# A change to a kernel

A Trainium2 kernel in raw Bass. Each change is traced through the code before it is run; then its result is given, and at the end why.

## The inputs

From the reference program:

~~~python
D_MODEL = 1024
BATCH = 1
SEQ = 512
DEPTH = 1
MEM_TOKENS = 256
D_FF = 2816
NORM_EPS = 1e-6
GDN_HEADS = 4
GDN_HEAD_DIM = 128
GDN_WIDTH = GDN_HEADS * GDN_HEAD_DIM
GDN_CONV = 4
GDN_CHUNK = 64
MOBA_HEADS = 4
MOBA_HEAD_DIM = 64
MOBA_WIDTH = MOBA_HEADS * MOBA_HEAD_DIM
MOBA_BLOCK = 256
MOBA_TOPK = 3
MOBA_Q_BLOCK = 128
MEM_HEADS = 4
MEM_HEAD_DIM = 64
MEM_WIDTH = MEM_HEADS * MEM_HEAD_DIM
D_MIX = GDN_WIDTH + MOBA_WIDTH + MEM_WIDTH
IN_SPLITS = (GDN_WIDTH, GDN_WIDTH, GDN_WIDTH, GDN_WIDTH, GDN_HEADS, GDN_HEADS,
             MOBA_WIDTH, MOBA_WIDTH, MOBA_WIDTH, MEM_WIDTH)
kernel_name = "hymba_gdn_moba_macaron_layer"
_drawn_inputs = setup_inputs
def setup_inputs(seed: int = 0) -> dict:
    key = jax.random.key(seed)
    ks = jax.random.split(key, 24)
    f32 = jnp.float32
    L = DEPTH
    d_in = sum(IN_SPLITS)
    def dense(k, fan_in, fan_out):
        return jax.random.normal(k, (L, fan_in, fan_out), f32) * fan_in ** -0.5
    def gain(k, n):
        return 1.0 + 0.02 * jax.random.normal(k, (L, n), f32)
    dt = jnp.exp(jax.random.uniform(ks[8], (L, GDN_HEADS), f32, math.log(1e-3), math.log(1e-1)))
    return {
        "x": jax.random.normal(ks[0], (BATCH, SEQ, D_MODEL), f32),
        "mem": jax.random.normal(ks[1], (BATCH, MEM_TOKENS, D_MODEL), f32),
        "ffn1_norm": gain(ks[2], D_MODEL),
        "ffn1_w_gate": dense(ks[3], D_MODEL, D_FF),
        "ffn1_w_up": dense(ks[4], D_MODEL, D_FF),
        "ffn1_w_down": dense(ks[5], D_FF, D_MODEL),
        "mix_norm": gain(ks[6], D_MODEL),
        "w_in": dense(ks[7], D_MODEL, d_in),
        "gdn_conv_w": jax.random.normal(ks[9], (L, GDN_CONV, 3 * GDN_WIDTH), f32) * GDN_CONV ** -0.5,
        "gdn_a_log": jnp.log(jax.random.uniform(ks[10], (L, GDN_HEADS), f32, 1.0, 16.0)),
        "gdn_dt_bias": dt + jnp.log(-jnp.expm1(-dt)),
        "gdn_out_norm": gain(ks[11], GDN_HEAD_DIM),
        "moba_q_norm": gain(ks[12], MOBA_HEAD_DIM),
        "moba_k_norm": gain(ks[13], MOBA_HEAD_DIM),
        "mem_norm": gain(ks[14], D_MODEL),
        "w_mem_kv": dense(ks[15], D_MODEL, 2 * MEM_WIDTH),
        "mem_q_norm": gain(ks[16], MEM_HEAD_DIM),
        "mem_k_norm": gain(ks[17], MEM_HEAD_DIM),
        "w_out": dense(ks[18], D_MIX, D_MODEL),
        "ffn2_norm": gain(ks[19], D_MODEL),
        "ffn2_w_gate": dense(ks[20], D_MODEL, D_FF),
        "ffn2_w_up": dense(ks[21], D_MODEL, D_FF),
        "ffn2_w_down": dense(ks[22], D_FF, D_MODEL),
    }
def setup_inputs(seed=0):
    import zlib
    import numpy as np
    out = dict(_drawn_inputs(seed))
    spreads = {}
    factors = {'ffn1_norm': 5.773,
     'mix_norm': 4.022,
     'gdn_out_norm': 20.352,
     'moba_q_norm': 196.241,
     'moba_k_norm': 144.86,
     'mem_norm': 32.981,
     'mem_q_norm': 27.458,
     'mem_k_norm': 33.616,
     'ffn2_norm': 34.517}
    for name, (base, spread) in spreads.items():
        noise = np.random.default_rng([zlib.crc32(name.encode()), seed]).standard_normal(out[name].shape)
        drawn = base * np.exp(spread * noise) if base else spread * noise
        out[name] = __import__('jax').numpy.asarray(drawn.astype(out[name].dtype))
    for name, factor in factors.items():
        out[name] = (out[name] * factor).astype(out[name].dtype)
    return out
~~~

## The kernel

This version passes the check below. Parts that the changes do not touch are left out, as marked.

~~~python
from contextlib import ExitStack
import concourse.bass as bass
from concourse import mybir
F32 = mybir.dt.float32
F32R = mybir.dt.float32r
ALU = mybir.AluOpType
ACT = mybir.ActivationFunctionType
AX = mybir.AxisListType
P = 128
T = 512
NC_ = T // P
D = 1024
KD = D // P
M = 256
MC = M // P
FG = 2816 // 256
H = 4
DH = 64
EPS = 1e-6
SCALE = DH ** -0.5
LEVELS = 7
SLOPES = [2.0 ** (-8.0 * (h + 1) / H) for h in range(H)]
U_MEM = 2
PIECES = [0, 1, 2, 4, 6, 8]
NP = len(PIECES) - 1
ENDS = [PIECES.index(4) - 1, NP - 1]
PAIR = 512
U_IN = 10
MV = 256 + 8
U_OUT = U_IN + 12
U_FFN = [0, U_OUT + 4]
U_SECOND = [4, U_FFN[1] + 2]
RAW = 2
RING = 3
EARLY = 4
HALF = T // 2
K2 = KD // 2
PIECE = 512
SLOTS = RING * 4
CLASSIC = (3, 2)
FAST = tuple(FG - n for n in CLASSIC)
UNITS = U_SECOND[1] + 3 * (CLASSIC[1] - 1)
BODY = 18
POOLED = 14
USED = BODY * FAST[0] + 3
LAST_DOWN = tuple(BODY * n + 4 for n in FAST)
LATE = tuple((0, n - 1) for n in FAST)
F0 = FAST[0]
(T_B11, T_1, T_3, T_2, T_B21, T_B22, T_4) = range(7)
C_ID, C_UP, C_ONE, C_NEG, C_LEV = 0, P, 2 * P, 3 * P, 4 * P
C_IDC = C_LEV + (LEVELS - 1) * DH
C_REL = C_IDC + DH
C_SEL = C_REL + T
C_BLK = C_SEL + 2
C_PICK = C_BLK + 4
C_N = C_PICK + 12
S_G1, S_GM, S_G2, S_GMEM = 0, KD, 2 * KD, 3 * KD
S_CONV = 4 * KD
S_OG = S_CONV + 12 * 4
S_MQ, S_MK, S_CQ, S_CK = S_OG + 1, S_OG + 2, S_OG + 3, S_OG + 4
S_ALOG = S_OG + 5
S_DT = S_ALOG + H
S_N = S_DT + H
def build(nc, stream, fast_stream, x_in, mem_in, ab_in, small_in, const_in, out):
    with ExitStack() as ctx:
        arena_bytes = 208 * 1024
        arena = ctx.enter_context(nc.sbuf_tensor("arena", [P, (arena_bytes - 600) // 4], F32))
        base = (nc.sbuf_base - arena_bytes + 600 + 255) // 256 * 256
        cursor = [base]
        def place(name, shape, dt=F32, at=None):
            size = 4
            for n in shape[1:]:
                size *= n
            if at is None:
                at = cursor[0]
                cursor[0] += (size + 31) // 32 * 32
            return nc.alloc_sbuf_tensor_at(name, shape, dt, offset=at), at, at + (size + 31) // 32 * 32
        def operand(name, at):
            hi, _, low_at = place(f"{name}_hi", [P, K2, HALF], F32R, at=at)
            lo, _, _ = place(f"{name}_lo", [P, K2, HALF], F32R, at=low_at)
            total, _, _ = place(f"{name}_sum", [P, K2, HALF], at=low_at)
            return hi, lo, total
        def sem(name):
            return ctx.enter_context(nc.semaphore(name))
        x, _, _ = place("x", [P, KD, T])
        ahi, a_hi0, _ = place("ahi", [P, KD, T], F32R)
        alo, a_lo0, _ = place("alo", [P, KD, T], F32R)
        raw, _, _ = place("raw", [P, RAW, 2048])
        whi, whi_at, _ = place("whi", [P, RING, 2048], F32R)
        wlo, wlo_at, _ = place("wlo", [P, RING, 2048], F32R)
        rbc, _, _ = place("rbc", [P, T])
        cst, _, _ = place("cst", [P, C_N])
        small, _, _ = place("small", [P, S_N])
        rtm, _, _ = place("rtm", [P, 3, NC_])
        rmem, _, _ = place("rmem", [P, 2, MC])
        msq_, _, _ = place("stat_mean", [P, 48])
        root, _, _ = place("stat_root", [P, 48])
        newt, _, _ = place("stat_newton", [P, 48])
        inv0, _, _ = place("stat_inv", [P, 48])
        rqk, _, _ = place("rqk", [P, 8, NC_])
        ratt, _, _ = place("ratt", [P, 6, NC_, 2])
        rmk, _, _ = place("rmk", [P, MC, H])
        gain_qk, _, _ = place("gain_qk", [P, 2])
        gates, _, _ = place("gates", [P, 16, 16])
        picks, _, _ = place("picks", [P, 4], F32R)
        columns_, columns_at, _ = place("columns", [P, P])
        column_parts, _, _ = place("column_parts", [P, 2, 16], F32R, at=columns_at + 64 * 4)
        factor_parts, _, _ = place("factor_parts", [P, 2, 32], F32R, at=columns_at)
        rowmax, _, _ = place("rowmax", [P, 4])
        negmax, _, _ = place("negmax", [P, 4])
        rowsum, _, _ = place("rowsum", [P, 4])
        rowinv, _, _ = place("rowinv", [P, 4])
        cursor[0] = (cursor[0] + 255) // 256 * 256
        mid = cursor[0]
        qkv, _, _ = place("qkv", [P, 12, T])
        z, z_at, _ = place("z", [P, H, T])
        mq, _, _ = place("mq", [P, 2, T])
        mk, _, _ = place("mk", [P, 2, T])
        cq, cq_at, _ = place("cq", [P, 2, T])
        mv, _, _ = place("mv", [P, NC_, M])
        ck, _, _ = place("ck", [P, 2, M])
        cv, _, _ = place("cv", [P, MC, M])
        kt, kt_at, _ = place("kt", [P, NC_, H, P])
        pt, pt_at, _ = place("pt", [P, NC_, H, P])
        xt, xt_at, _ = place("xt", [P, NC_, H, P])
        dec, dec_at, _ = place("dec", [P, H, P])
        at_, at_at, _ = place("at", [P, 2, H, P])
        abr, _, _ = place("abr", [P, MV], at=dec_at)
        abhi, _, nxt = place("abhi", [P, MV], F32R, at=at_at)
        ablo, _, _ = place("ablo", [P, MV], F32R, at=nxt)
        _, spare, _ = place("spare", [P, T])
        top = cursor[0]
        assert top <= base + arena_bytes - 600, (top, base + arena_bytes)
        cin, _, nxt = place("cin", [P, 2, T + 4], at=kt_at)
        sqk, _, _ = place("sqk", [P, 4, T], at=xt_at)
        sqa, _, _ = place("sqa", [P, 4, T], at=z_at)
        blocks_, _, _ = place("blocks", [P, 2 * H, P], F32R, at=xt_at)
        blocks = blocks_[:, :, DH:P]
        pairs_pick, _, _ = place("pairs_pick", [P, 8, DH], F32R, at=z_at + 3 * T * 4)
        one = T * 4
        two = 2 * one
        slot = (U_OUT - 1) % RING * 2048 * 4
        bm, xn = ([place(f"{n}{pair}", [P, 2, H, DH], at=(kt_at + two, whi_at + slot)[pair] + i * one)[0]
                   for pair in range(2)] for i, n in enumerate(("bm", "xn")))
        ty = [place(f"ty{pair}", [P, 2, T], at=(pt_at + two, whi_at + slot + two)[pair])[0] for pair in range(2)]
        mem_prob = [place(f"mem_prob{i}", [P, M], at=(spare if i < 2 else xt_at + two + one) + i % 2 * M * 4)[0]
                    for i in range(4)]
        mem_ptr, _, _ = place("mem_ptr", [P, 2, MC, P], at=xt_at + two)
        decs = [dec, dec, dec, place("dec3", [P, H, P], at=whi_at + slot + two)[0]]
        prob = [place(f"prob{i}", [P, T], at=a_hi0 + i * one)[0] for i in range(4)]
        ptr = [place(f"ptr{i}", [P, 2, NC_, P], at=wlo_at + slot + i * two)[0] for i in range(2)]
        rsb, _, nxt = place("rsb", [P, H, P], at=a_lo0)
        vsb, _, nxt = place("vsb", [P, H, P], at=nxt)
        state, _, _ = place("state", [P, 2, H, P], at=nxt)
        gbuf, _, nxt = place("gbuf", [P, 2, T], at=mid)
        raw_gate, _, _ = place("raw_gate", [P, 2048], at=nxt)
        hhi, _, nxt = place("hhi", [P, 4, T], F32R, at=nxt)
        hlo, _, nxt2 = place("hlo", [P, 4, T], F32R, at=nxt)
        sqx, _, _ = place("sqx", [P, KD, T], at=z_at)
        memx, _, nxt = place("memx", [P, KD, M], at=kt_at)
        memhi, _, nxt = place("memhi", [P, KD, M], F32R, at=nxt)
        memlo, _, nxt = place("memlo", [P, KD, M], F32R, at=nxt)
        memsq, _, _ = place("memsq", [P, KD, M], at=cq_at)
        warm, _, _ = place("warm", [P, P], F32R, at=mid)
        msum, _, _ = place("msum", [P, M], at=at_at + 3 * M * 4)
        p6_at = nxt2
        mksq, _, nxt2 = place("mksq", [P, 2, M], at=nxt2)
        ck_rows, _, _ = place("ck_rows", [P, MC, M], at=spare)
        assert nxt2 <= z_at
        ahi2, _, _ = place("ahi2", [P, KD, T], F32R, at=kt_at)
        alo2, _, _ = place("alo2", [P, KD, T], F32R, at=z_at)
        sqx2, _, nxt2 = place("sqx2", [P, KD, T], at=mid + 2 * T * 4)
        sum_hi, sum_lo, ones_r = ([place(f"sum{s}_{i}", [P, T], F32R, at=end - (KD - i) * T * 4)[0]
                                   for s, end in ((0, z_at + KD * T * 4), (2, nxt2))] for i in (1, 2, 7))
        x_hi, x_lo, x_sq = (ahi, ahi, ahi2), (alo, alo, alo2), (sqx, sqx, sqx2)
        p6, _, nxt2 = place("p6", [P, 2, HALF], at=p6_at)
        u2, _, nxt2 = place("u2", [P, 2, HALF], at=nxt2)
        assert nxt2 <= z_at
        EIGHT = 2 * K2 * HALF * 4
        t_at = [[z_at, z_at + EIGHT, z_at + 2 * EIGHT, a_hi0, a_hi0 + EIGHT, a_lo0, a_lo0 + EIGHT],
                [a_lo0, a_lo0 + EIGHT, cq_at, kt_at, kt_at + EIGHT, z_at, z_at + EIGHT]]
        tt = [[operand(f"t{j}_ffn{f}", t_at[f][j]) for j in range(7)] for f in range(2)]
        xn_at = [kt_at, a_hi0]
        x_norm = [place(f"xn_ffn{f}", [P, KD, T], at=xn_at[f])[0] for f in range(2)]
        raw_down = [place(f"raw_down{f}", [P, 2048], at=(kt_at + EIGHT, dec_at)[f])[0] for f in range(2)]
        sums = [[place(f"sums{f}_{g}", [P, 2048], at=(xt_at, xn_at[f])[g])[0] for g in range(2)] for f in range(2)]
        assert nxt <= top
        psum = [ctx.enter_context(nc.psum_tensor(f"bank{i}", [P, T], F32)) for i in range(8)]
        ident, upper = cst[:, C_ID:C_ID + P], cst[:, C_UP:C_UP + P]
        ones, negmask = cst[:, C_ONE:C_ONE + P], cst[:, C_NEG:C_NEG + P]
        headsel = cst[:, C_SEL:C_SEL + 2]
        def level(l):
            return cst[:, C_LEV + l * DH:C_LEV + (l + 1) * DH]
        def over_heads(ap):
            return ap.unsqueeze(1).broadcast_to([P, H, DH])
        def heads(bank):
            return psum[bank][:, :].rearrange("p (h t) -> p h t", h=H)
        def pairs_of(bank):
            return psum[bank][:, :].rearrange("p (j h t) -> p j h t", j=2, h=H)
        half = (slice(0, DH), slice(DH, P))
        def turned(q, r):
            return slice(P * q + DH * r, P * q + DH * r + DH)
        def product(q, r):
            return slice(M + P * r + DH * q, M + P * r + DH * q + DH)
        def y_out(j, q):
            return slice(P * j + DH * q, P * j + DH * q + DH)
        def s_out(j, q):
            return slice(M + P * j + DH * q, M + P * j + DH * q + DH)
        def step(bank):
            return psum[bank][:, M:T].rearrange("p (j q t) -> p j q t", j=2, q=2)
        def col(c):
            return small[:, c:c + 1]
        def places(pos, n):
            while n:
                at = (PIECE // 128 + pos) % SLOTS
                m = min(n, SLOTS - at)
                yield at * PIECE, m * PIECE
                pos, n = pos + m, n - m
        def down_at(f, i):
            return BODY * i + (14 if i in LATE[f] else 8)
        def piece_at(f, i, q):
            return BODY * i + (q if q < 8 or i in LATE[f] else q + 4)
        def before_last(f):
            return U_SECOND[f] + 3 * (CLASSIC[f] - 2) + 1
        def in_ring(parts, at, n):
            return parts[:].rearrange("p s n -> p (s n)")[:, at:at + n]
        def raw_unit(u):
            return raw_gate[:] if u == EARLY else raw[:, u % RAW, :]
        def raw_of(f, g):
            return raw_down[f][:] if g == 2 else raw[:, (g + UNITS * f) % RAW, :]
        def x_block(f, j, l):
            return x_norm[f][:, K2 * j:K2 * (j + 1), HALF * l:HALF * (l + 1)]
        def t_source(f, j):
            return {T_B11: x_block(f, 0, 0), T_1: tt[f][T_1][2][:], T_3: x_block(f, 0, 1), T_2: tt[f][T_2][2][:],
                    T_B21: x_block(f, 1, 0), T_4: tt[f][T_4][2][:], T_B22: x_block(f, 1, 1)}[j]
        def quarters(tiles, b, i):
            q = tiles[:, 2 * b:2 * b + 2, :].rearrange("p a (l t) -> p (a l) t", l=2)
            return q[:, 0::3, :] if i == 0 else q[:, 1:3, :]
        def two(i):
            return gbuf[:, i, :].rearrange("p (l t) -> p l t", l=2)
        (G_A, G_B, G_NEG, G_EXP, G_LN, G_G, G_EB, G_BETA, G_GC, G_GL, G_GT, G_EG, G_EGL, G_ET,
         G_RKB, G_SR) = range(16)
        G_GK = G_EXP
        G_IRK, G_LB = G_NEG, G_SR
        def gate(n, m=1):
            return gates[:, n:n + m, :]
        def gate_hc(n):
            return gates[:, n, :].rearrange("p (h c) -> p h c", h=H)
        def gcol(n, h, c):
            return gates[:, n, h * NC_ + c:h * NC_ + c + 1]
        cst_in, tables_in, small_sem, out_done = (sem(n) for n in ("cst_in", "tables_in", "small_sem", "out_done"))
        gate_out = sem("gate_out")
        mem_sems = [sem(f"mem_in{i}") for i in range(2)]
        w0_in = [sem(f"w0_in{i}") for i in range(NP - 2)]
        half_in = [sem(f"half_in{i}") for i in range(2)]
        warm_ready = sem("warm_ready")
        piece_hi, piece_lo = sem("piece_hi"), sem("piece_lo")
        gain_ready, cv_raw = sem("gain_ready"), sem("cv_raw")
        x_sem = [sem(f"x_in{i}") for i in range(NP)]
        raw_in = [sem(f"raw_in{i}") for i in range(RAW)]
        w_hi, w_lo, w_used = sem("w_hi"), sem("w_lo"), sem("w_used")
        fast_in = [sem(f"fast_in{g}") for g in range(3)]
        xn_ready, t_sum, t_hi, t_lo, t2_lo = (sem(n) for n in ("xn_ready", "t_sum", "t_hi", "t_lo", "t2_lo"))
        s_ready, f_hi, f_lo, f_down_lo, f_used = (
            sem(n) for n in ("s_ready", "f_hi", "f_lo", "f_down_lo", "f_used"))
# ... lines 266 to 340 left out
        def _(sp):
# ... lines 342 to 366 left out
            def fast(f, i, g):
                n = (3 * F0 + 1) * f + 3 * i + g
                sp.dma_start(raw_of(f, g), fast_stream[n:n + 1, :, :].rearrange("o p n -> (o p) n")
                             ).then_inc(fast_in[g], 16)
            def ffn_units(f):
                for i in range(FAST[f]):
                    for g in range(2):
                        if i == 0:
                            sp.wait_ge(w_lo, before_last(f) + 1 + g)
                        else:
                            sp.wait_ge(f_lo, POOLED * (F0 * f + i - 1) + (11, 14)[g])
                        fast(f, i, g)
                    if i > 0:
                        sp.wait_ge(f_down_lo, (F0 + 1) * f + i)
# ... lines 381 to 384 left out
                sp.wait_ge(f_down_lo, (F0 + 1) * f + FAST[f])
                n = (3 * F0 + 1) * f + 3 * FAST[f]
# ... lines 387 to 392 left out
            for u in range(U_IN, UNITS):
                if u < U_IN + RAW:
                    sp.wait_ge(f_lo, POOLED * (F0 - 1) + (11, 14)[u % RAW])
# ... lines 396 to 408 left out
        def _(pool):
# ... lines 410 to 419 left out
            def piece_low(f, i, q):
# ... lines 421 to 425 left out
                pool.wait_ge(f_hi, (BODY * F0 + 4) * f + pos + 1)
                for ring_at, n in places(pos, 1):
                    nc.gpsimd.tensor_tensor(in_ring(wlo, ring_at, n), whole[:, PIECE * at:PIECE * (at + 1)],
                                            in_ring(whi, ring_at, n).bitcast(F32), ALU.subtract).then_inc(f_lo, 1)
            def ffn_low(f):
                for i in range(FAST[f]):
                    for q in range(POOLED):
# ... lines 433 to 438 left out
            def last_down_low(f):
                pool.wait_ge(f_hi, (BODY * F0 + 4) * f + LAST_DOWN[f])
# ... lines 441 to 484 left out
        def _(act):
            A = nc.scalar
            A.dma_start(small[:], small_in).then_inc(small_sem, 16)
            def weight_hi(u):
                act.wait_ge(raw_in[u % RAW], u // RAW * 16 + 16)
                if u == U_IN:
                    act.wait_ge(f_used, BODY * (F0 - 1) + 11)
# ... lines 492 to 578 left out
            def pieces_high(f, i, q, n):
                if i == FAST[f]:
                    pos = LAST_DOWN[f]
                    g, src, at = 2, "raw", 0
                    act.wait_ge(fast_in[2], 16 * ((F0 + 1) * f + FAST[f] + 1))
                else:
# ... lines 585 to 588 left out
                    if src == "raw":
                        act.wait_ge(fast_in[g], 16 * ((F0 + (g == 2)) * f + i + 1))
                    else:
                        act.wait_ge(s_ready, 4 * (F0 * f + i) + 2 * g + (1 if at == 0 else 2))
# ... lines 593 to 606 left out
            def p6_copy(f, i, g):
                n = 2 * (F0 * f + i) + g
                act.wait_ge(four_done, n + 1)
                A.activation(p6[:, g, :], psum[2 * g][:, HALF:T], ACT.Copy).then_inc(p6_sb, 1)
            def fast_silu(f, i, e):
                if e == 0:
                    act.wait_ge(x_bank_done, 2 * (F0 * f + i) + 1)
                    act.wait_ge(h_lo, 2 * FG * f + 2 * (i + CLASSIC[f]))
                else:
                    act.wait_ge(y_fixed, 2 * (F0 * f + i) + 1)
# ... lines 617 to 965 left out
        def _(dve):
# ... lines 967 to 1142 left out
            def first_sums(f, i, g):
                r, s_ = raw_of(f, g), sums[f][g]
                dve.wait_ge(fast_in[g], 16 * (F0 * f + i + 1))
                if i > 0:
                    dve.wait_ge(f_lo, POOLED * (F0 * f + i - 1) + (11, 14)[g])
# ... lines 1148 to 1151 left out
            def other_sums(f, i, g):
# ... lines 1153 to 1155 left out
                dve.wait_ge(s_ready, 4 * (F0 * f + i) + 2 * g + 1)
# ... lines 1157 to 1161 left out
            def down_low(f, i):
                dve.wait_ge(f_hi, (BODY * F0 + 4) * f + down_at(f, i) + 4)
# ... lines 1164 to 1169 left out
            def combine(f, i, g):
                n = 2 * (F0 * f + i) + g
# ... lines 1172 to 1176 left out
            def fix(f, i, g):
                n = 2 * (F0 * f + i) + g
# ... lines 1179 to 1182 left out
            def fast_hidden(f, i):
                for e in range(2):
                    dve.wait_ge(silu_done, 2 * FG * f + 2 * (i + CLASSIC[f]) + e + 1)
                    if e == 0:
                        dve.wait_ge(x_bank_done, 2 * (F0 * f + i) + 2)
                    else:
                        dve.wait_ge(y_fixed, 2 * (F0 * f + i) + 2)
                    V.tensor_tensor(gbuf[:, e, :], psum[2 + e][:], gbuf[:, e, :], ALU.mult).then_inc(h_done, 1)
            def fast_hidden_low(f, i):
                b = (i + CLASSIC[f]) % 2
                for e in range(2):
                    dve.wait_ge(h_hi, 2 * FG * f + 2 * (i + CLASSIC[f]) + e + 1)
                    V.tensor_tensor(quarters(hlo, b, e), two(e), quarters(hhi, b, e).bitcast(F32),
                                    ALU.subtract).then_inc(h_lo, 1)
            def ffn_add(before, d):
                dve.wait_ge(down_done, before + (d + 1))
                V.scalar_tensor_tensor(out=x[:, d, :], in0=psum[4 + d % 4][:], scalar=0.5, in1=x[:, d, :],
                                       op0=ALU.mult, op1=ALU.add).then_inc(x_added, 1)
            def ffn(f):
                d0 = KD * FG * f
                gate_scale(f, 0)
                if f == 1:
                    link(V.tensor_copy(psum[R_BANKS[f]][:], rbc[:]))
                hidden(f, 0)
                if f == 0:
                    dve.wait_ge(ck_raw, MC)
                    dve.wait_ge(ck_sq, MC)
                    for c in range(MC):
                        V.tensor_copy(cv[:, c, :], psum[4 + c][:, M:2 * M]).then_inc(cv_raw, 1)
                    link(V.tensor_reduce(rmk[:].rearrange("p c h -> p (c h)"),
                                         mksq[:].rearrange("p c (h d) -> p (c h) d", h=H), AX.X, ALU.add))
                    link(V.tensor_copy(rbc[:], psum[R_BANKS[f]][:]))
                normalize(f)
                if f == 0:
                    mem_sums()
                gate_scale(f, 1)
                t_total(f, T_1)
                t_total(f, T_3)
                t_low(f, T_B11)
                t_low(f, T_1)
                last = CLASSIC[f] - 1
                if last > 1:
                    for d in range(K2):
                        ffn_add(d0, d)
                    hidden(f, 1, low=False)
                    for d in range(K2, KD):
                        ffn_add(d0, d)
                    hidden_low(f, 1)
                t_low(f, T_3)
                weight_sums(f, 0, 0)
                if last > 1:
                    gate_scale(f, last)
                before = d0 + KD * (last - 1)
                if f == 0:
                    dve.wait_ge(ab_hi, 1)
                    V.tensor_tensor(ablo[:], abr[:], abhi[:].bitcast(F32), ALU.subtract).then_inc(ab_lo, 1)
                t_total(f, T_2)
                t_total(f, T_4)
                ffn_add(before, 0)
                ffn_add(before, 1)
                ffn_add(before, 2)
                if f == 1:
                    ffn_add(before, 3)
                first_sums(f, 0, 1)
                if f == 0:
                    ffn_add(before, 3)
                other_sums(f, 0, 1)
                hidden(f, last, low=False)
                t_low(f, T_B21)
                ffn_add(before, 4)
                ffn_add(before, 5)
                t_low(f, T_B22)
                ffn_add(before, 6)
                ffn_add(before, 7)
                combine(f, 0, 0)
                t_low(f, T_4)
                hidden_low(f, last)
                for i in range(FAST[f]):
                    before = d0 + KD * (i + CLASSIC[f] - 1)
                    if i > 0 and i - 1 not in LATE[f]:
                        fix(f, i - 1, 1)
                        fast_hidden(f, i - 1)
                        fast_hidden_low(f, i - 1)
                    if i == 0:
                        combine(f, 0, 1)
                        down_low(f, 0)
                        first_sums(f, 1, 0)
                        fix(f, 0, 0)
                        other_sums(f, 1, 0)
                        fix(f, 0, 1)
                        ffn_add(before, 0)
                        ffn_add(before, 1)
                        fast_hidden(f, 0)
                        ffn_add(before, 2)
                        ffn_add(before, 3)
                        weight_sums(f, 1, 1)
                        fast_hidden_low(f, 0)
                        for d in range(K2, KD):
                            ffn_add(before, d)
                    elif i == FAST[f] - 1:
                        combine(f, i, 0)
                        combine(f, i, 1)
                        down_low(f, i)
                        fix(f, i, 0)
                        fix(f, i, 1)
                        ffn_add(before, 0)
                        ffn_add(before, 1)
                        fast_hidden(f, i)
                        ffn_add(before, 2)
                        ffn_add(before, 3)
                        fast_hidden_low(f, i)
                        for d in range(K2, KD):
                            ffn_add(before, d)
                    else:
                        combine(f, i, 0)
                        down_low(f, i)
                        combine(f, i, 1)
                        for d in range(3):
                            ffn_add(before, d)
                        weight_sums(f, i + 1, 0)
                        for d in range(3, KD):
                            ffn_add(before, d)
                        weight_sums(f, i + 1, 1)
                        fix(f, i, 0)
                dve.wait_ge(x_added, d0 + KD * (FG - 1))
            x_stat_wide(0, 0)
            ffn(0)
            for d in range(KD):
                ffn_add(KD * (FG - 1), d)
                if d >= 1:
                    x_low(1, S_GM, d - 1)
            x_low(1, S_GM, KD - 1)
            V.memset(cin[:, :, 0:3], 0.0).then_inc(dve_chain, 1)
            links[0] += 1
            x_stat(1, 1)
            dve.wait_ge(dve_chain, links[0])
            def evacuate(q, dst):
                dve.wait_ge(p_done, q + 1)
                V.tensor_tensor(dst, psum[in_bank(q)][:], rbc[:], ALU.mult).then_inc(p_evac, 1)
            def conv(q):
                o, i = psum[CONV_BANKS[q % 2]][:], cin[:, q % 2, :]
                dve.wait_ge(p_evac, q + 1)
                if q >= 2:
                    dve.wait_ge(qkv_ready, q - 1)
                w = S_CONV + 4 * q
                link(V.tensor_scalar(o, i[:, 0:T], col(w), None, ALU.mult))
                for j in (1, 2):
                    link(V.scalar_tensor_tensor(out=o, in0=i[:, j:j + T], scalar=col(w + j), in1=o,
                                                op0=ALU.mult, op1=ALU.add))
                V.scalar_tensor_tensor(out=o, in0=i[:, 3:3 + T], scalar=col(w + 3), in1=o,
                                       op0=ALU.mult, op1=ALU.add).then_inc(conv_done, 1)
            turned_sums = psum[7][:].rearrange("p (c j t) -> p j c t", c=NC_, j=4)[:, :, :, 0]
            def token_sums(ap):
                return ap.rearrange("p (j c) -> p j c", j=4)
            for q in range(12):
                if q == 2:
                    ck_scale()
                if q == 6:
                    ck_finish()
                if q >= 2:
                    dve.wait_ge(conv_done, q - 1)
                evacuate(q, cin[:, q % 2, 3:3 + T])
                conv(q)
                if q == 9:
                    dve.wait_ge(qk_turned, 1)
                    V.tensor_scalar(token_sums(msq_[:, 0:16]), turned_sums, 1.0, EPS, ALU.mult,
                                    ALU.add).then_inc(qk_read, 1)
            def mv_evacuate(c):
# ... lines 1351 to 1742 left out
        def _(pe):
# ... lines 1744 to 1842 left out
            def seventh(f, i, q, j, bank, h, start, fresh, done=None):
                pe.wait_ge(f_lo, POOLED * (F0 * f + i) + q + 1)
# ... lines 1845 to 1867 left out
            def last_three(f, i, g):
                q, xb, yb = 8 + 3 * g, 2 * g, 2 * g + 1
                pe.wait_ge(c22_done, 2 * (F0 * f + i) + g + 1)
# ... lines 1871 to 1897 left out
            def ffn(f, stage):
# ... lines 1899 to 1945 left out
                for i in range(FAST[f]):
# ... lines 1947 to 1957 left out
                    pe.wait_ge(f_down_lo, (F0 + 1) * f + i + 1)
# ... lines 1959 to 1963 left out
                pe.wait_ge(f_down_lo, (F0 + 1) * f + FAST[f] + 1)
# ... lines 1965 to 2602 left out
~~~

## The check

Each version is built for the chip and then run in the instruction-level simulator with its race detector on. The run must end, and the outputs must be finite and agree with the reference within bounds. A version can fail by a data race, a semaphore race, a deadlock, NaN or inf, wrong values, a read of memory that it has not written, or a refusal by the build. The simulator fills memory that was never written with NaN and refuses most reads of bytes that still belong to an earlier tile.

## Change 1, to the kernel above

~~~diff
--- before.py
+++ after.py
@@ -85,6 +85,7 @@
         x, _, _ = place("x", [P, KD, T])
         ahi, a_hi0, _ = place("ahi", [P, KD, T], F32R)
         alo, a_lo0, _ = place("alo", [P, KD, T], F32R)
+        cursor[0] += 64
         raw, _, _ = place("raw", [P, RAW, 2048])
         whi, whi_at, _ = place("whi", [P, RING, 2048], F32R)
         wlo, wlo_at, _ = place("wlo", [P, RING, 2048], F32R)
@@ -177,8 +178,10 @@
         u2, _, nxt2 = place("u2", [P, 2, HALF], at=nxt2)
         assert nxt2 <= z_at
         EIGHT = 2 * K2 * HALF * 4
-        t_at = [[z_at, z_at + EIGHT, z_at + 2 * EIGHT, a_hi0, a_hi0 + EIGHT, a_lo0, a_lo0 + EIGHT],
-                [a_lo0, a_lo0 + EIGHT, cq_at, kt_at, kt_at + EIGHT, z_at, z_at + EIGHT]]
+        t_at = [[z_at + 8, z_at + EIGHT + 24, z_at + 2 * EIGHT + 40, a_hi0 + 16, a_hi0 + EIGHT + 48, a_lo0 + 52,
+                 a_lo0 + EIGHT + 56],
+                [a_lo0 + 4, a_lo0 + EIGHT + 12, cq_at + 20, kt_at - 36, kt_at + EIGHT - 28, z_at + 44,
+                 z_at + EIGHT + 60]]
         tt = [[operand(f"t{j}_ffn{f}", t_at[f][j]) for j in range(7)] for f in range(2)]
         xn_at = [kt_at, a_hi0]
         x_norm = [place(f"xn_ffn{f}", [P, KD, T], at=xn_at[f])[0] for f in range(2)]
~~~

### Trace

1. Hunks. (a) `cursor[0] += 64` after `alo` moves `raw`, `whi`, `wlo` and the small tiles up to the next rounding. (b) `t_at` gives each of the 14 activation operands a small byte offset, so `t{j}_ffn{f}_hi`, `_lo` and `_sum` move. No semaphore, PSUM bank or shape changes.

2. Does the pad grow the arena? Bytes from base before the change: `x`, `ahi`, `alo` 49152; `raw` 16384; `whi` and `wlo` 49152; `rbc` 2048; `cst` 5984; `small` 384. That makes 123104. The statistics tiles, `gates`, `picks`, `columns` and row tiles bring it to 126048. Rounding to 256 gives `mid` = 126208. With the pad the sum is 126112, which also rounds to 126208. `mid` and `top` do not move, and the pad is free.

3. Size of one operand: `[P, K2, HALF]` is 4 * 256 * 4 = 4096 bytes, so hi plus low is 8192 = `EIGHT`. The sum shares the low half. All offsets are multiples of 4, which meets the Trainium skill's SBUF rule that an operand starts at a multiple of its element size.

4. FFN 0, z side: z+8..z+8200, z+8216..z+16408, z+16424..z+24616. These are disjoint. `z`, `mq`, `mk`, `cq` and `mv` end at z+24576, so `T_3`'s low part covers the first 40 bytes of `ck`. Is `ck` live then? `ck_rows` lies at `spare`, and DVE calls `ck_scale()` and `ck_finish()` at q == 2 and q == 6, after `ffn(0)`. These names suggest that `ck` is filled later, but the bodies are left out, so this stays open.

5. FFN 0, a side: a_hi0+16..+8208, then a_hi0+8240 to a_lo0+48, then a_lo0+52..+8244, then a_lo0+8248..a_lo0+16440. The last crosses `alo`'s end at 16384 by 56 bytes, inside the 64-byte pad. `raw` is untouched.

6. FFN 1, a_lo0 and kt: a_lo0+4..+8196 and +8204..+16396 end in the pad. kt−36..kt+8156 and kt+8164..kt+16356 are disjoint; the first covers the last 36 bytes of `cv`, whose memory attention precedes FFN 2 in the layer.

7. FFN 1, z and cq. With cq_at = z + 8192 + 4096 + 4096 = z+16384, `T_3` starts at `cq_at + 20` = z+16404 and its hi runs to z+20500. `T_B22` is z+44..z+8236. `T_4` is `z_at + EIGHT + 60` = z+8252: hi to z+12348, low and sum to z+16444. So `T_4`'s low/sum and `T_3`'s hi share z+16404..z+16444, which is 40 bytes: the last ten columns of one and the first ten of the other, in every partition.

8. Are both live together? DVE in `ffn(1)` issues `t_total(f, T_3)`, later `t_low(f, T_3)`, then `t_total(f, T_4)` and finally `t_low(f, T_4)`. The last two write the shared bytes, after `T_3`'s hi is made for its low subtraction. The parts of `T_3` and `T_4` are made once before `for i in range(FAST[f])`, and FAST[1] = 11 − 2 = 9 units consume them. `T_3`'s hi is therefore overwritten before most of its uses.

9. Is the write ordered against TensorE's reads? The printed DVE order puts `combine(f, 0, 0)` and adds before `t_low(f, T_4)`. `combine(f, 0, 1)` comes in the loop afterwards. The printed `seventh` waits on `f_lo` for weight pieces, and nothing printed ties the g = 1 products of unit 0 to the T_4 low write, nor the write to them. Waits for the activations have no reason to link T_3's reader with T_4's writer, since the old layout kept them apart. The bodies of `t_total`, `t_low` and parts of `seventh` are left out, so an incidental ordering cannot be excluded entirely.

10. If all accesses happened to be ordered, units 1 to 8 would on a chip still multiply `T_3`'s hi with ten columns holding T_4's low residues, and the first FFN 2 tokens would be wrong by far more than rounding.

11. Remaining overlays: `x_norm` for FFN 1 is a_hi0..a_lo0, ending before a_lo0+4. `sums[1][0]` begins at xt = kt+16384, above kt+16356. `hhi`, `hlo`, `p6` and `u2` stay below z. The `whi_at` and `wlo_at` overlays move together with their parents.

12. Forecast: the 40-byte overlap of `T_4` low and `T_3` hi in FFN 1 is certain. DVE writes bytes that TensorE reads under another name without a wait between them, so a data race is expected first.

Verdict before the run: it fails with a data race (chance of passing: 4 in 100).

### Result

The version was refused by the build.

~~~text
AssertionError: SBUF tensor t0_ffn0_hi_144 offset=167432 not aligned to 32
  line 2603, in kernel: build(nc, *args)
  line 185, in build: tt = [[operand(f"t{j}_ffn{f}", t_at[f][j]) for j in range(7)] for f in range(2)]
  line 79, in operand: hi, _, low_at = place(f"{name}_hi", [P, K2, HALF], F32R, at=at)
  line 77, in place: return nc.alloc_sbuf_tensor_at(name, shape, dt, offset=at), at, at + (size + 31) // 32 * 32
~~~

## Trying a fix

The message names `t0_ffn0_hi_144`, the first operand placed: its offset 167432 is z_at + 8, and 167432 = 32 * 5232 + 8, so the allocator refuses it. Change 1's `t_at` set this off; step 3 tested only element size. The other 13 entries also miss 32: `z_at`, `a_hi0`, `a_lo0`, `cq_at`, `kt_at` and `EIGHT` are multiples of 32, but 4, 12, 16, 20, 24, 28, 36, 40, 44, 48, 52, 56 and 60 are not. The repair must give every entry a multiple of 32 and keep neighbours 8192 bytes apart. It must also cure step 7's overlap: in FFN 1, `T_4` and `T_3` take the same shift. The 64-byte pad stays. Rounding inside `place` would hide the choice of neighbours, so `t_at` is the place.

~~~diff
--- before.py
+++ after.py
@@ -179,8 +179,8 @@
         assert nxt2 <= z_at
         EIGHT = 2 * K2 * HALF * 4
-        t_at = [[z_at + 8, z_at + EIGHT + 24, z_at + 2 * EIGHT + 40, a_hi0 + 16, a_hi0 + EIGHT + 48, a_lo0 + 52,
-                 a_lo0 + EIGHT + 56],
-                [a_lo0 + 4, a_lo0 + EIGHT + 12, cq_at + 20, kt_at - 36, kt_at + EIGHT - 28, z_at + 44,
-                 z_at + EIGHT + 60]]
+        t_at = [[z_at, z_at + EIGHT, z_at + 2 * EIGHT + 32, a_hi0 + 32, a_hi0 + EIGHT + 32, a_lo0 + 32,
+                 a_lo0 + EIGHT + 32],
+                [a_lo0 + 32, a_lo0 + EIGHT + 32, cq_at + 32, kt_at - 32, kt_at + EIGHT - 32, z_at + 32,
+                 z_at + EIGHT + 32]]
         tt = [[operand(f"t{j}_ffn{f}", t_at[f][j]) for j in range(7)] for f in range(2)]
         xn_at = [kt_at, a_hi0]
~~~

All 14 offsets are now multiples of 32. In FFN 1 `T_4` ends at z_at + 16416, where `T_3` begins; the a side ends 32 bytes past `alo`, inside the pad. FFN 0's first two stay unshifted, so `T_1` does not reach `memsq`. `T_3` enters `ck` by 32 bytes and FFN 1's `T_2` enters `cv`, both likely dead then. The main risk is a left-out wait that frees `ahi`, `alo`, `ahi2` or `alo2` by chunk, which shifted writes would cross. Chance of passing: 79 in 100.

The patched version passed the check.

The pass confirms that the multiples of 32 satisfy the builder and that the check finds no fault with the shifts in the simulator. The waits that would order the shifted writes are in left-out lines, so the printed code alone does not show why. The patched version was not run on a chip. The patch cures the fault for the check. It gives up the fine offsets: twelve of the fourteen operands keep a shift, each of 32 bytes, and two keep none. Closing the overlap in the same edit was not tested alone. FFN 1's `T_3` also enters `ck` by 32 bytes, which the forecast omits; that `ck` and `cv` are dead was a guess, marked likely.

## Why change 1 failed

The rule comes from the message: a tensor placed by `nc.alloc_sbuf_tensor_at`, called as `place` calls it, needs an offset that is a multiple of 32. The element-alignment rule in the Trainium skill's SBUF page concerns instruction operands and does not replace this builder check.

Before the change `t_at` held bare bases and multiples of `EIGHT`, and the low half starts 4096 bytes after the hi half, so both halves kept the alignment.

On a chip. The build refuses this version, so no program exists and nothing reaches a chip.

The trace in hindsight. Step 3 fell short. Its sentence "All offsets are multiples of 4, which meets the Trainium skill's SBUF rule" is true, but the step took the operand rule as the only alignment rule. It did not test the offsets against the allocator, which `place` calls before the kernel issues its instructions. The printed `place` hints at a coarser unit: it rounds each size with `(size + 31) // 32 * 32`, and `base` is rounded to 256. Dividing the new offsets by 32 would have raised the question; the strict rule itself is stated only by the message.

Step 12 ranked a race first, which a refused build cannot reach. The overlap in step 7 recounts correctly at 40 bytes. Whether it would race or give wrong values was not run. Step 10's "the first FFN 2 tokens" does not follow from the printed lines either: `t_source` takes `T_3` from `x_block(f, 0, 1)`, whose tokens start at 256, and the lines that combine the products are left out.

The list of overlays in steps 4 to 7 and 11 is also incomplete. In FFN 0 `T_1` ends at z+16408, 24 bytes into `memsq`, and in FFN 1 `T_3` ends at z+24596, 20 bytes into `ck`. Neither crossing played a part in the refusal.

To carry over. When a change adds byte offsets to tensors placed at explicit SBUF addresses with `alloc_sbuf_tensor_at`, test each offset modulo 32 before tracing overlaps; a multiple of the element size is not enough for this builder.
